# A change to a kernel

A Trainium2 kernel in Tile. Each change is traced through the code before it is run; then its result is given, and at the end why.

## The inputs

From the reference program:

~~~python
D_MODEL = 2048
BATCH = 1
SEQ = 1024
DEPTH = 2
POOL_WIDTH = D_MODEL // 2
POOL_WINDOWS = (2, 4, 8, 16)
POOL_GROUP = POOL_WIDTH // len(POOL_WINDOWS)
DIFF_WIDTH = D_MODEL // 2
DIFF_HEAD_DIM = 64
DIFF_HEADS = DIFF_WIDTH // (2 * DIFF_HEAD_DIM)
AB_WIDTH = POOL_WIDTH + DIFF_WIDTH
AB_IN = POOL_WIDTH + 3 * DIFF_WIDTH + AB_WIDTH
FOURIER_WIDTH = D_MODEL
FOURIER_GROUPS = 4
FOURIER_GROUP = FOURIER_WIDTH // FOURIER_GROUPS
C_IN = 2 * FOURIER_WIDTH
Q_BLOCK = 128
NORM_EPS = 1e-6
N_AB_LAYERS = (DEPTH + 1) // 2
N_C_LAYERS = DEPTH // 2
kernel_name = "hybrid_pool_diffattn_fourier_encoder"
_first_inputs = setup_inputs
~~~

The reference program's inputs, by name, type and shape:

~~~text
x: float32 [1, 1024, 2048]
c: float32 [1, 2048]
norm_w: float32 [2, 2048]
ada_w: float32 [2, 2048, 6144]
ada_b: float32 [2, 6144]
w_in_ab: float32 [1, 2048, 6144]
w_pool: float32 [1, 4, 256, 256]
pool_scale: float32 [1, 1024]
q_norm_w: float32 [1, 64]
k_norm_w: float32 [1, 64]
lambda_q1: float32 [1, 64]
lambda_k1: float32 [1, 64]
lambda_q2: float32 [1, 64]
lambda_k2: float32 [1, 64]
subln_w: float32 [1, 128]
w_out_ab: float32 [1, 2048, 2048]
w_in_c: float32 [1, 2048, 4096]
w_fourier: float32 [1, 4, 512, 512]
w_out_c: float32 [1, 2048, 2048]
~~~

## The kernel

This version passes the check below. Parts that the changes do not touch are left out, as marked.

~~~python
from contextlib import ExitStack
import numpy as np
import concourse.bass as bass
import concourse.tile as tile
from concourse import mybir
from concourse.masks import make_identity
from concourse._compat import with_exitstack
F32 = mybir.dt.float32
F32R = mybir.dt.float32r
I32 = mybir.dt.int32
AF = mybir.ActivationFunctionType
ALU = mybir.AluOpType
PSUM = bass.MemoryType.PSUM
DRAM = bass.MemoryType.DRAM
D = 2048
S = 1024
KT = 16
ADA_BUFS, T_BUFS = 3, 5
YA = 7
AHEAD = {2: 6, 5: 8, 7: 10, 9: 12, 12: 14}
BESIDE = 14
HEADS = 8
EPS = 1e-6
WINDOWS = (2, 4, 8, 16)
LAMBDA_INIT = 0.8 - 0.6
NP = 516
SEG = 258
AB_HALF = (36, 37, 38)
AB_START = (32, 33, 34, 35)
AB_ORDER = (35, 0, 1, 39, 2, 3, 4, 5, 6, 7) + tuple(
    t for j in range(8) for t in (8 + j, 16 + j, 24 + j)) + tuple(range(40, 48))
C_C, C_NW, C_AB, C_PS, C_QW, C_KW, C_SUB, C_LAM = 0, 16, 48, 144, 152, 153, 154, 155
N_COLS = 159
@with_exitstack
def encoder_trunk_kernel(ctx, tc, xT, cols, ada_ss, ada_rest, ab_half, ab_mid, ab_tail, ab_start, ab_rest, w_pool, ab_out,
                         c_start, c_gate, c_u, w4ab, w4mid, o_start, c_out,
                         t_edge, t_dist, t_cosc, t_sinc, t_alt, t_cosp, t_sinp, t_altp, out,
                         stop=99, dbg=None):
    nc = tc.nc
    P = 128
    def finish(**t):
        for n in t:
            if dbg and n in dbg:
                nc.sync.dma_start(dbg[n], t[n])
    dr = ctx.enter_context(tc.tile_pool(name="dr", bufs=1, space=DRAM))
    def scratch(name, shape):
        return dr.tile(shape, F32, name=name, tag=name)
    ya_d = scratch("ya_d", [8, P, S])
    ga_d = scratch("ga_d", [8, P, S])
    q_d = scratch("q_d", [HEADS, 4, P, 4, 256])
    k_d = scratch("k_d", [HEADS, P, 2, S])
    v_d = scratch("v_d", [HEADS, P, 2, S])
    gb_d = scratch("gb_d", [HEADS, P, S])
    xp_d = scratch("xp_d", [KT, P, S])
    yb_d = scratch("yb_d", [HEADS, P, S])
    x1_d = scratch("x1_d", [KT, P, S])
    sg_d = scratch("sg_d", [KT, P, S])
    heo_d = scratch("heo_d", [KT, P, S])
    m1_d = scratch("m1_d", [4, 2, P, 2, 2, 512])
    m1x_d = scratch("m1x_d", [4, P, 2, 512])
    yc_d = scratch("yc_d", [KT, P, S])
    yae_d = scratch("yae_d", [KT, P, NP])
    cst = ctx.enter_context(tc.tile_pool(name="cst", bufs=1))
    def const(name, shape, dt=F32):
        return cst.tile(shape, dt, name=name, tag=name)
    col = const("col", [P, N_COLS])
    nc.sync.dma_start(col, cols)
    edge = const("edge", [P, 4, 16])
    nc.sync.dma_start(edge, t_edge)
    ident = const("ident", [P, P])
    make_identity(nc, ident)
    ones = const("ones", [P, P])
    nc.vector.memset(ones, 1.0)
    ones_r = const("ones_r", [P, P], F32R)
    nc.vector.tensor_copy(ones_r, ones)
    blk_r = const("blk_r", [P, P], F32R)
    nc.vector.tensor_scalar(out=blk_r, in0=ones, scalar1=0.0, scalar2=None, op0=ALU.mult)
    for r in (slice(0, 64), slice(64, 128)):
        nc.vector.tensor_copy(blk_r[r, r], ones[r, r])
    eps_c = const("eps_c", [P, 1])
    nc.vector.memset(eps_c, EPS)
    shift = [const(f"shift{i}", [P, KT]) for i in range(2)]
    scale = [const(f"scale{i}", [P, KT]) for i in range(2)]
    gate = [const(f"gate{i}", [P, KT]) for i in range(2)]
    nc.scalar.preload_act_table_set("natural_log_exp_and_others")
    cact = const("cact", [P, KT])
    nc.scalar.activation(cact, col[:, C_C:C_C + 16], AF.Exp, scale=-1.0)
    nc.vector.tensor_scalar(out=cact, in0=cact, scalar1=1.0, scalar2=None, op0=ALU.add)
    nc.vector.reciprocal(out=cact, in_=cact)
    nc.vector.tensor_tensor(out=cact, in0=cact, in1=col[:, C_C:C_C + 16], op=ALU.mult)
    qw = const("qw", [P, HEADS])
    for h in range(HEADS):
        nc.vector.tensor_scalar(out=qw[:, h:h + 1], in0=col[:, C_QW:C_QW + 1],
                                scalar1=2.0 ** (h + 1 - 3), scalar2=None, op0=ALU.mult)
    subw = const("subw", [P, 1])
    nc.vector.tensor_scalar(out=subw, in0=col[:, C_SUB:C_SUB + 1], scalar1=1.0 - LAMBDA_INIT,
                            scalar2=None, op0=ALU.mult)
    neglam = const("neglam", [P, 1])
    wp = ctx.enter_context(tc.tile_pool(name="wp", bufs=3))
    py = ctx.enter_context(tc.tile_pool(name="py", bufs=16))
    def split(src, hi, lo, eng):
        nc.scalar.copy(hi, src)
        eng.tensor_tensor(out=lo, in0=src, in1=hi.bitcast(F32), op=ALU.subtract)
    def split_w(src, eng):
        n = src.shape[-1]
        wh = wp.tile([P, NP], F32R, name="wh", tag="wh")
        wl = wp.tile([P, NP], F32R, name="wl", tag="wl")
        split(src, wh[:, :n], wl[:, :n], eng)
        return wh, wl
    def load_w(src, eng=None):
        raw = wp.tile([P, 2, src.shape[-1]], F32, name="raw", tag="raw")
        nc.sync.dma_start(raw, src)
        for u in range(2):
            yield split_w(raw[:, u], eng or nc.gpsimd)
    H0, H1 = slice(0, 512), slice(512, 1024)
    PASSES = ((0, 0), (1, 0), (0, 1))
    def mm_k(ps, w, a, first, last, halves=(H0, H1), passes=PASSES):
        for i, j in passes:
            for hs in halves:
                nc.tensor.matmul(ps[:, hs], lhsT=w[i], rhs=a[j][:, hs],
                                 start=(first and i + j == 0), stop=(last and j == 1))
    def side_by_side(ps, w, a, first, last, halves, order=range(4)):
        for passes in (PASSES[:2], PASSES[2:]):
            for m in order[:len(ps)]:
                mm_k(ps[m], cols_of(w, m), a, first, last, halves[m], passes)
    def cols_of(w, j):
        return [p[:, 128 * j:128 * j + 128] for p in w]
    def stream(src, order=range(KT // 2)):
        for kc in order:
            for u, w in enumerate(load_w(src[kc])):
                yield 2 * kc + u, w
    def start_tiles(ps, weights, act, halves=((H0, H1),) * 4, ahead={}, first=True, count=KT):
        for n, (k, w) in enumerate(weights):
            a = act(k)
            side_by_side(ps, w, a, first and n == 0, n == count - 1, halves)
            if k in ahead:
                act(ahead[k])
    def m_tile(ps, chunks, act, halves=(H0, H1), first=True, last=True):
        k, k_n = 0, sum(src.shape[-1] // 64 for src in chunks)
        for src in chunks:
            for w in load_w(src):
                for j in range(src.shape[-1] // 128):
                    mm_k(ps, cols_of(w, j), act[k], first and k == 0, last and k == k_n - 1, halves)
                    k += 1
    class Halves:
        def __init__(self, *t):
            self.t = t
        def __getitem__(self, key):
            return self.t[key[1] is H1]
    def rsqrt_piece(r0, w, sums, count, hs):
        nc.scalar.activation(r0[:, hs], sums[:, hs], AF.Ln, bias=eps_c, scale=1.0 / count)
        nc.scalar.activation(r0[:, hs], r0[:, hs], AF.Exp, scale=-0.5)
        nc.scalar.activation(w[:, hs], r0[:, hs], AF.Square)
        nc.vector.scalar_tensor_tensor(out=w[:, hs], in0=sums[:, hs], scalar=count * EPS, in1=w[:, hs],
                                       op0=ALU.add, op1=ALU.mult)
        nc.vector.tensor_scalar(out=w[:, hs], in0=w[:, hs], scalar1=-0.5 / count, scalar2=1.5,
                                op0=ALU.mult, op1=ALU.add)
        nc.vector.tensor_tensor(out=r0[:, hs], in0=r0[:, hs], in1=w[:, hs], op=ALU.mult)
    def rsqrt_mean(pool, sums, count, tag="t"):
        r0 = pool.tile([P, S], F32, name="r0", tag=tag)
        w = pool.tile([P, S], F32, name="w", tag=tag)
        for hs in (H0, H1) if isinstance(sums, Halves) else (slice(0, S),):
            rsqrt_piece(r0, w, sums, count, hs)
        return r0
    def ada_chunk(acc, w, kc):
        for u in range(2):
            k, a = 2 * kc + u, acc[u % len(acc)]
            if k < len(acc):
                nc.vector.tensor_scalar(out=a, in0=w[:, u], scalar1=cact[:, k:k + 1], scalar2=None,
                                        op0=ALU.mult)
            else:
                nc.vector.scalar_tensor_tensor(out=a, in0=w[:, u], scalar=cact[:, k:k + 1],
                                               in1=a, op0=ALU.mult, op1=ALU.add)
    def column(pst, acc):
        for b in range(4):
            nc.tensor.matmul(pst[:, b:b + 1], lhsT=acc[:, 128 * b:128 * b + 128], rhs=ones[:, 0:1],
                             start=True, stop=True)
    def set_shift(i, k, n, pst):
        o = C_AB + 48 * i + k
        nc.vector.tensor_tensor(out=shift[i][:, k:k + n], in0=pst, in1=col[:, o:o + n], op=ALU.add)
    def set_scale(i, k, n, pst):
        o = C_AB + 48 * i + 16 + k
        s = scale[i][:, k:k + n]
        nc.vector.tensor_tensor(out=s, in0=pst, in1=col[:, o:o + n], op=ALU.add)
        nc.vector.scalar_tensor_tensor(out=s, in0=s, scalar=1.0,
                                       in1=col[:, C_NW + 16 * i + k:C_NW + 16 * i + k + n],
                                       op0=ALU.add, op1=ALU.mult)
    def set_gate(i, k, n, pst):
        o = C_AB + 48 * i + 32 + k
        nc.vector.tensor_tensor(out=gate[i][:, k:k + n], in0=pst, in1=col[:, o:o + n], op=ALU.add)
    px = ExitStack()
    pz = px.enter_context(tc.tile_pool(name="pz", bufs=16, reuse_waits="tile"))
    st, psx = ExitStack(), ExitStack()
    psp = psx.enter_context(tc.tile_pool(name="ps0", bufs=3, space=PSUM))
    sp = st.enter_context(tc.tile_pool(name="start", bufs=T_BUFS))
    nw_b = col[:, C_AB + 16:C_AB + 32]
    nc.vector.scalar_tensor_tensor(out=nw_b, in0=nw_b, scalar=1.0,
                                   in1=col[:, C_NW:C_NW + 16], op0=ALU.add, op1=ALU.mult)
    hs_r = [None] * KT
    ps = Halves(*[psp.tile([P, 512], F32, name="ps", tag="ps") for _ in range(2)])
    xs = []
    for k in range(KT):
        x = pz.tile([P, S], F32, name="x", tag="z")
        nc.sync.dma_start(x, xT[k])
        xs.append(x)
        sq = sp.tile([P, S], F32, name="sq", tag="t")
        nc.scalar.activation(sq, x, AF.Square)
        for hs in (H0, H1):
            nc.tensor.matmul(ps[:, hs], lhsT=ones, rhs=sq[:, hs], start=(k == 0), stop=(k == KT - 1))
    def ada_of(G):
        acc = [sp.tile([P, 512], F32, name=f"acc{i}", tag=f"acc{i}", bufs=2) for i in range(2)]
        for kc in range(8):
            w = sp.tile([P, 2, 512], F32, name="w", tag="ada", bufs=ADA_BUFS)
            nc.sync.dma_start(w, ada_ss[G, kc])
            ada_chunk(acc, w, kc)
        return acc[0], nc.vector.tensor_tensor(out=acc[0], in0=acc[0], in1=acc[1], op=ALU.add)
    ada0 = ada_of(0)
    with tc.issue_after(ada0[1].ins):
        rstd = rsqrt_mean(sp, ps, D)
    lam2 = const("lam2", [P, 2])
    for i in range(2):
        nc.vector.tensor_tensor(out=lam2[:, i:i + 1], in0=col[:, C_LAM + 2 * i:C_LAM + 2 * i + 1],
                                in1=col[:, C_LAM + 2 * i + 1:C_LAM + 2 * i + 2], op=ALU.mult)
    ps = psp.tile([P, 512], F32, name="col", tag="col", bufs=1)
    nc.tensor.matmul(ps[:, 0:2], lhsT=ones, rhs=lam2, start=True, stop=True)
    nc.scalar.activation(lam2, ps[:, 0:2], AF.Exp)
    nc.vector.tensor_tensor(out=neglam, in0=lam2[:, 1:2], in1=lam2[:, 0:1], op=ALU.subtract)
    nc.vector.tensor_scalar(out=neglam, in0=neglam, scalar1=-LAMBDA_INIT, scalar2=None, op0=ALU.add)
    def h_piece(k, x, hf, hh, hl, i, eng, mul, hs):
        mul.tensor_tensor(out=hf[:, hs], in0=x[:, hs], in1=rstd[:, hs], op=ALU.mult)
        for dst in (hh, hf):
            nc.scalar.activation(dst[:, hs], hf[:, hs], AF.Identity, scale=scale[i][:, k:k + 1],
                                 bias=shift[i][:, k:k + 1])
        eng.tensor_tensor(out=hl[:, hs], in0=hf[:, hs], in1=hh.bitcast(F32)[:, hs], op=ALU.subtract)
    def make_h(k, x, hf, i, pool, tag, eng, mul):
        hh = pool.tile([P, S], F32R, name="hh", tag=tag)
        hl = pool.tile([P, S], F32R, name="hl", tag=tag)
        h_piece(k, x, hf, hh, hl, i, eng, mul, slice(0, S))
        hs_r[k] = (hh, hl)
    def h_of(k):
        if hs_r[k] is None:
            G = k // 2
            acc, _ = ada0 if G == 0 else ada_of(G)
            pst = psp.tile([P, 512], F32, name="col", tag="col", bufs=1)
            column(pst, acc)
            for kk in (2 * G, 2 * G + 1):
                nc.scalar.activation(scale[0][:, kk:kk + 1], pst[:, 2 + kk % 2:3 + kk % 2], AF.Identity,
                                     scale=col[:, C_NW + kk:C_NW + kk + 1], bias=nw_b[:, kk:kk + 1])
                nc.scalar.activation(shift[0][:, kk:kk + 1], pst[:, kk % 2:1 + kk % 2], AF.Identity,
                                     bias=col[:, C_AB + kk:C_AB + kk + 1])
                hf = sp.tile([P, S], F32, name="hf", tag="t")
                make_h(kk, xs[kk], hf, 0, *((py, "y") if kk < 8 else (pz, "z")), nc.gpsimd,
                       nc.gpsimd if kk % 2 else nc.vector)
        return hs_r[k]
    def silu_out(dst, src, n=S):
        y = sp.tile([P, S], F32, name="sg", tag="t")
        nc.scalar.activation(y[:, :n], src, AF.Silu)
        nc.sync.dma_start(dst, y[:, :n])
    acc_ps = [psp.tile([P, S], F32, name="ps", tag="ps") for _ in AB_HALF]
    start_tiles(acc_ps, stream(ab_half, range(3)), h_of, ahead={0: 2, 2: 4}, count=6)
    parts = []
    for ps in acc_ps:
        parts.append(sp.tile([P, S], F32, name="part", tag="part", bufs=3))
        nc.scalar.copy(parts[-1], ps)
    acc_ps = [psp.tile([P, S], F32, name="ps", tag="ps") for _ in range(3)]
    acc_ps.append(psp.tile([P, 512], F32, name="psh", tag="psh", bufs=1))
    start_tiles(acc_ps, stream(ab_start), h_of, ((H0, H1),) * 3 + ((H0,),), AHEAD)
    for t, ps in zip(AB_START[:3], acc_ps):
        silu_out(ga_d[t - 32], ps)
    silu_out(ga_d[AB_START[3] - 32, :, H0], acc_ps[3], 512)
    for i, t in enumerate(AB_HALF):
        ps = psp.tile([P, S], F32, name="ps", tag="ps")
        m_tile(ps, [ab_mid[i], ab_tail[i]], hs_r[6:])
        nc.vector.tensor_tensor(out=parts[i], in0=ps, in1=parts[i], op=ALU.add)
        silu_out(ga_d[t - 32], parts[i])
    st.close()
    psx.close()
    pw = ExitStack()
    wk = pw.enter_context(tc.tile_pool(name="wk1", bufs=4, side="right", reuse_waits="tile"))
    def ada_work():
        for G in range(16):
            acc = wk.tile([P, 512], F32, name="acc", tag="acc", bufs=1)
            for kc in range(8):
                w = wk.tile([P, 2, 512], F32, name="adaw", tag="ada", bufs=2)
                nc.sync.dma_start(w, ada_rest[G, kc])
                ada_chunk([acc], w, kc)
                if kc % 3 == 2:
                    yield
            pst = psp.tile([P, S], F32, name="aux", tag="aux")
            column(pst, acc)
            part, k = G // 4, 4 * (G % 4)
            ((lambda *a: set_gate(0, *a)), (lambda *a: set_shift(1, *a)),
             (lambda *a: set_scale(1, *a)), (lambda *a: set_gate(1, *a)))[part](k, 4, pst[:, 0:4])
            yield
    pooled = {}
    def open_u(ps):
        u = wk.tile([P, 1040], F32, name="u", tag="t")
        nc.vector.memset(u[:, 0:8], 0.0)
        nc.vector.memset(u[:, 1032:1040], 0.0)
        nc.scalar.copy(u[:, 8:1032], ps)
        return u
    def evac_u(t, u):
        g, w = t // 2, WINDOWS[t // 2]
        s2 = wk.tile([P, 1040], F32, name="s2", tag="s2", bufs=1)
        nc.gpsimd.tensor_tensor(out=s2[:, 1:1039], in0=u[:, 0:1038], in1=u[:, 1:1039], op=ALU.add)
        win = s2
        if w >= 4:
            s4 = wk.tile([P, 1040], F32, name="s4", tag="t")
            nc.vector.tensor_tensor(out=s4[:, 2:1038], in0=s2[:, 1:1037], in1=s2[:, 3:1039], op=ALU.add)
            win = s4
        if w >= 8:
            nc.gpsimd.tensor_tensor(out=s2[:, 4:1036], in0=s4[:, 2:1034], in1=s4[:, 6:1038], op=ALU.add)
            win = s2
        if w >= 16:
            nc.vector.tensor_tensor(out=s4[:, 8:1032], in0=s2[:, 4:1028], in1=s2[:, 12:1036], op=ALU.add)
            win = s4
        p = wk.tile([P, S], F32, name="p", tag="t")
        nc.vector.scalar_tensor_tensor(out=p, in0=win[:, 8:1032], scalar=1.0 / w, in1=u[:, 8:1032],
                                       op0=ALU.mult, op1=ALU.subtract)
        for a, e in ((0, 0), (1016, 8)):
            nc.vector.tensor_tensor(out=p[:, a:a + 8], in0=win[:, 8 + a:16 + a],
                                    in1=edge[:, g, e:e + 8], op=ALU.mult)
            nc.vector.tensor_tensor(out=p[:, a:a + 8], in0=p[:, a:a + 8], in1=u[:, 8 + a:16 + a],
                                    op=ALU.subtract)
        ph = wk.tile([P, S], F32R, name="ph", tag="sh", bufs=2)
        pl = wk.tile([P, S], F32R, name="pl", tag="sl", bufs=2)
        split(p, ph, pl, nc.gpsimd)
        pooled[t] = (ph, pl)
        if t % 2 == 0:
            return None
        def product():
            raw = wk.tile([P, 512], F32, name="rp", tag="ada", bufs=2)
            nc.sync.dma_start(raw, w_pool[g])
            w = [wk.tile([P, 512], F32R, name=f"wpl{i}", tag=f"wpl{i}", bufs=1) for i in range(2)]
            split(raw, *w, nc.gpsimd)
            for d in range(2):
                y = wk.tile([P, S], F32, name="ga", tag="t")
                nc.sync.dma_start(y, ga_d[2 * g + d])
                po = psp.tile([P, S], F32, name="aux", tag="aux")
                for k in range(2):
                    mm_k(po, cols_of(w, 2 * k + d), pooled[t - 1 + k], k == 0, k == 1)
                c = C_PS + 2 * g + d
                nc.vector.scalar_tensor_tensor(out=y, in0=po, scalar=col[:, c:c + 1], in1=y,
                                               op0=ALU.mult, op1=ALU.mult)
                nc.sync.dma_start(ya_d[2 * g + d], y)
        return product
    def evac_qk(ps, w_col, store):
        sq = wk.tile([P, S], F32, name="sq", tag="t")
        nc.scalar.activation(sq, ps, AF.Square)
        sh = wk.tile([P, S], F32R, name="sh", tag="sh", bufs=2)
        sl = wk.tile([P, S], F32R, name="sl", tag="sl", bufs=2)
        split(sq, sh, sl, nc.vector)
        pn = psp.tile([P, S], F32, name="aux", tag="aux")
        for n, part in enumerate((sh, sl)):
            for hs in (H0, H1):
                nc.tensor.matmul(pn[:, hs], lhsT=blk_r, rhs=part[:, hs], start=(n == 0), stop=(n == 1))
        r = rsqrt_mean(wk, pn, 64)
        nc.vector.scalar_tensor_tensor(out=r, in0=ps, scalar=w_col, in1=r, op0=ALU.mult, op1=ALU.mult)
        sh = wk.tile([P, S], F32R, name="sh", tag="sh", bufs=2)
        sl = wk.tile([P, S], F32R, name="sl", tag="sl", bufs=2)
        split(r, sh, sl, nc.gpsimd)
        store(sh.bitcast(F32), sl.bitcast(F32))
    def store_q(h):
        def f(hi, lo):
            for j in range(2):
                for n, part in enumerate((hi, lo)):
                    for r in range(2):
                        nc.sync.dma_start(
                            q_d[h, :, 64 * r:64 * r + 64, 2 * j + n].rearrange("a p c -> p a c"),
                            part[64 * j:64 * j + 64].rearrange("p (a c) -> p a c", a=4))
        return f
    def store_k(h):
        def f(hi, lo):
            for j in range(2):
                for n, part in enumerate((hi, lo)):
                    nc.sync.dma_start(k_d[h, 64 * n:64 * n + 64, j], part[64 * j:64 * j + 64])
        return f
    def evac_v(h, ps):
        v = wk.tile([P, S], F32, name="v", tag="t")
        nc.scalar.copy(v, ps)
        pv = psp.tile([P, S], F32, name="aux", tag="aux")
        for t in range(8):
            nc.tensor.transpose(pv[:, 128 * t:128 * t + 128], v[:, 128 * t:128 * t + 128], ident)
        sh = wk.tile([P, S], F32R, name="sh", tag="sh", bufs=2)
        sl = wk.tile([P, S], F32R, name="sl", tag="sl", bufs=2)
        split(pv, sh, sl, nc.vector)
        nc.sync.dma_start(v_d[h, :, 0], sh.bitcast(F32))
        nc.sync.dma_start(v_d[h, :, 1], sl.bitcast(F32))
    last_silu = []
    def evac(t, ps):
        if t < 8:
            return evac_u(t, open_u(ps))
        if t < 16:
            evac_qk(ps, qw[:, t - 8:t - 7], store_q(t - 8))
        elif t < 24:
            evac_qk(ps, col[:, C_KW:C_KW + 1], store_k(t - 16))
        elif t < 32:
            evac_v(t - 24, ps)
        else:
            y = wk.tile([P, S], F32, name="sg", tag="t")
            last_silu[:] = [nc.scalar.activation(y, ps, AF.Silu).ins]
            nc.sync.dma_start(ga_d[t - 32] if t < 40 else gb_d[t - 40], y)
    psx = ExitStack()
    psp = psx.enter_context(tc.tile_pool(name="ps1", bufs=2, space=PSUM, reuse_waits="tile"))
    p2 = ExitStack()
    def head_load(h):
        kk = []
        for j in range(2):
            kk.append(pa.tile([P, S], F32R, name="k", tag="k", bufs=3))
            nc.gpsimd.dma_start(kk[j], k_d[h, :, j])
        return kk
    def q_load(h, pr):
        q = pa.tile([P, 4, 256], F32R, name="q", tag="q")
        nc.gpsimd.dma_start(q, q_d[h, pr])
        return q
    units = []
    def new_unit(u):
        h, t = divmod(u, 8)
        unit = dict(h=h, t=t, s=[], sm=pa.tile([P, 8], F32, name="sm", tag="sm", bufs=6))
        unit["k"] = head_load(h) if t == 0 else units[-1]["k"]
        unit["q"] = q_load(h, t // 2) if t % 2 == 0 else units[-1]["q"]
        units.append(unit)
    ada_it, later = ada_work(), None
    for n, t in enumerate(AB_ORDER):
        if t == 40:
            for _ in ada_it:
                pass
            pw.close()
            pa = p2.enter_context(tc.tile_pool(name="att1", bufs=2, side="right", reuse_waits="tile"))
            wk = pw.enter_context(tc.tile_pool(name="wk1b", bufs=3, side="right", reuse_waits="tile"))
        ps = psp.tile([P, S], F32, name="ps", tag="ps" if n else "aux")
        if n == 0:
            m_tile(ps, [ab_rest[n, 0], ab_rest[n, 1]], hs_r, (H1,))
            y = wk.tile([P, S], F32, name="sg", tag="t")
            nc.scalar.activation(y[:, 0:512], ps[:, H1], AF.Silu)
            nc.sync.dma_start(ga_d[t - 32, :, H1], y[:, 0:512])
        else:
            m_tile(ps, [ab_rest[n, 0], ab_rest[n, 1]], hs_r)
# ... lines 439 to 441 left out
        if t == 43:
            dist = pa.tile([P, 1920], F32, name="dist", tag="dist", bufs=1)
# ... lines 444 to 456 left out
    pb = px.enter_context(tc.tile_pool(name="att2", bufs=2, reuse_waits="tile"))
    pd = px.enter_context(tc.tile_pool(name="att0", bufs=2, side="right", reuse_waits="tile"))
    psx = ExitStack()
    psa = psx.enter_context(tc.tile_pool(name="ps2", bufs=1, space=PSUM, reuse_waits="tile"))
    def load_y(keep, ktag, pool, src, tag, eng=None):
        t = pool.tile([P, S], F32, name="yt", tag=tag)
        nc.sync.dma_start(t, src)
        yh = keep.tile([P, S], F32R, name="yh", tag=ktag)
        yl = keep.tile([P, S], F32R, name="yl", tag=ktag)
        split(t, yh, yl, eng or nc.gpsimd)
        return yh, yl
    def out_a():
        for m in range(BESIDE):
            w2 = list(load_w(ab_out[m, 0]))
            x = pd.tile([P, S], F32, name="xo", tag="xo", bufs=1)
            nc.sync.dma_start(x, xT[m])
            for hs in (H0, H1):
                po = psa.tile([P, 512], F32, name="po", tag="po", bufs=1)
# ... lines 475 to 485 left out
    def scores(unit, j):
        off = 896 - 128 * unit["t"]
        tq, sm = unit["t"] % 2, unit["sm"]
        pq = psa.tile([P, S], F32, name="pq", tag="pq", bufs=2)
# ... lines 490 to 493 left out
        e = pb.tile([P, S], F32, name=f"s{j}", tag=f"s{j}", bufs=3 - j)
# ... lines 495 to 506 left out
    def turn(unit, b):
        tq, a = unit["t"] % 2, unit["s"][0]
        qs = slice(128 * tq, 128 * tq + 128)
        pt = psa.tile([P, 4, P], F32, name="pt", tag="pt", bufs=2)
        for i in range(4):
            kt = 4 * b + i
            nc.tensor.transpose(pt[:, i], a[:, 128 * kt:128 * kt + 128], ident)
        split(pt, unit["th"][:, 4 * b:4 * b + 4, qs], unit["tl"][:, 4 * b:4 * b + 4, qs], nc.vector)
    def values(unit, b):
        if b == 0:
            unit["po"] = psa.tile([P, 256], F32, name="pav", tag="pav", bufs=1)
# ... lines 518 to 527 left out
    def head_norm(h, oc):
        sq = pd.tile([P, S], F32, name="sqo", tag="g", bufs=1)
        nc.scalar.activation(sq, oc, AF.Square, scale=2.0 ** -32)
        th = pb.tile([P, S], F32R, name="sqh", tag="nh", bufs=1)
        tl = pb.tile([P, S], F32R, name="sql", tag="nl", bufs=1)
        split(sq, th, tl, nc.gpsimd)
        yield
        pst = psa.tile([P, 512], F32, name="pst", tag="pav", bufs=1)
# ... lines 536 to 540 left out
        z = pa.tile([P, 6, 8], F32, name="z8", tag="z8", bufs=1)
        zi = pa.tile([P, 8], I32, name="zi", tag="zi", bufs=1)
# ... lines 543 to 558 left out
        zh = pa.tile([P, 8], F32R, name="zh", tag="zh", bufs=1)
        nc.vector.tensor_copy(zh, z[:, 4])
        nc.vector.tensor_tensor(out=z[:, 5], in0=z[:, 4], in1=zh.bitcast(F32), op=ALU.subtract)
        dh = pb.tile([P, 8, P], F32R, name="dh", tag="nh", bufs=1)
        dl = pb.tile([P, 8, P], F32R, name="dl", tag="nl", bufs=1)
        for dst, r in ((dh, zh.bitcast(F32)), (dl, z[:, 5])):
            nc.gpsimd.tensor_tensor(out=dst,
                                    in0=ident.rearrange("p (o n) -> p o n", o=1).broadcast_to([P, 8, P]),
                                    in1=r.rearrange("p (t o) -> p t o", o=1).broadcast_to([P, 8, P]),
                                    op=ALU.mult)
        yield
        g = pd.tile([P, S], F32, name="g", tag="g", bufs=1)
        nc.sync.dma_start(g, gb_d[h])
        nc.gpsimd.tensor_tensor(out=g, in0=oc, in1=g, op=ALU.mult)
        for b, hs in enumerate((H0, H1)):
            pr = psa.tile([P, 512], F32, name="pr", tag="pav", bufs=1)
# ... lines 575 to 577 left out
            if b == 0:
                yield
        nc.gpsimd.tensor_tensor(out=oc, in0=oc, in1=g, op=ALU.mult)
        nc.sync.dma_start(yb_d[h], oc)
        yield
    N = 8 * HEADS
    def open_unit(unit, last):
        h, t = unit["h"], unit["t"]
        if t == 0:
            unit["v"] = [pb.tile([P, S], F32R, name="v", tag="v", bufs=3) for _ in range(2)]
            for n in range(2):
                nc.gpsimd.dma_start(unit["v"][n], v_d[h, :, n])
            unit["oc"] = pa.tile([P, S], F32, name="oc", tag="t")
        else:
            unit["v"], unit["oc"] = last["v"], last["oc"]
        if t % 2 == 0:
            unit["th"] = pb.tile([P, 8, 256], F32R, name="th", tag="th")
            unit["tl"] = pb.tile([P, 8, 256], F32R, name="tl", tag="tl")
        else:
            unit["th"], unit["tl"] = last["th"], last["tl"]
    ya = [load_y(py, "y", pa, ya_d[k], "t", nc.gpsimd if k % 2 else nc.vector) for k in range(YA)]
    with tc.issue_after(last_silu[0]):
        ya += [load_y(py, "y", pa, ya_d[k], "t", nc.gpsimd if k % 2 else nc.vector) for k in range(YA, 8)]
    beside, spent, norm = out_a(), 0, []
    START, EACH, TAIL = 12, 9, (24, 30, 0)
    PASS, EVAC = 16, 150
    pace = dict(now=0, due=0, shut=0, done=0)
    def fill(n):
        pace["due"] = min(pace["due"] + n, 48 * BESIDE - pace["done"])
        while pace["due"] and pace["now"] >= pace["shut"]:
            next(beside, None)
            pace["due"] -= 1
            pace["done"] += 1
            pace["now"] += PASS
            if pace["done"] % 24 == 0:
                pace["shut"] = pace["now"] + EVAC
    def other(f, cost, *args):
        f(*args)
        pace["now"] += cost
# ... lines 617 to 651 left out
    pz = px.enter_context(tc.tile_pool(name="pz2", bufs=16, reuse_waits="tile"))
    pw = ExitStack()
    wk = pw.enter_context(tc.tile_pool(name="wk3", bufs=4, side="right", reuse_waits="tile"))
    psx = ExitStack()
    psp = psx.enter_context(tc.tile_pool(name="ps3", bufs=3, space=PSUM, reuse_waits="tile"))
    yb = [load_y(pz, "z", wk, yb_d[k], "t") for k in range(8)]
    pss = Halves(*[psp.tile([P, 512], F32, name="pss", tag="aux", bufs=2) for _ in range(2)])
    full = {m: psp.tile([P, S], F32, name="ps", tag="ps") for m in range(BESIDE, KT)}
    for m in full:
        m_tile(full[m], [ab_out[m, 0]], ya, last=False)
    def squares(t, hs):
        nc.vector.scalar_tensor_tensor(out=t.x[:, hs], in0=t.ps[:, hs], scalar=gate[0][:, t.m:t.m + 1],
                                       in1=t.x[:, hs], op0=ALU.mult, op1=ALU.add)
        nc.scalar.activation(t.sq[:, hs], t.x[:, hs], AF.Square)
        split(t.sq[:, hs], t.sh[:, hs], t.sl[:, hs], nc.vector)
    def sums(t, halves, first=False, last=False):
        for n, part in enumerate((t.sh, t.sl)):
            for hs in halves:
                nc.tensor.matmul(pss[:, hs], lhsT=ones_r, rhs=part[:, hs],
                                 start=(first and n == 0), stop=(last and n == 1))
    def products(t, w2, halves, ks=range(8)):
        for k in ks:
            mm_k(t.ps, cols_of(w2[k // 4], k % 4), yb[k], k == 0 and t.m < BESIDE, k == 7, halves)
    class Tile1:
        def __init__(self, m, pool, tag):
            self.m = m
            self.x = wk.tile([P, S], F32, name="x1", tag="t")
            nc.sync.dma_start(self.x, xp_d[m] if m < BESIDE else xT[m])
            self.sq = pool.tile([P, S], F32, name="sq", tag=tag)
            self.sh = wk.tile([P, S], F32R, name="sh", tag="sh", bufs=2)
            self.sl = wk.tile([P, S], F32R, name="sl", tag="sl", bufs=2)
    order = list(range(BESIDE, KT)) + list(range(BESIDE))
    for m in order[:-2]:
        t = Tile1(m, wk, "t")
        t.ps = full[m] if m in full else psp.tile([P, S], F32, name="ps", tag="ps")
# ... lines 687 to 690 left out
    tc.keep_in_program_order(nc.scalar.preload_act_table_set("natural_log_exp_and_others"))
    ta, tb = [Tile1(m, py, "y") for m in order[-2:]]
    ta.ps = psp.tile([P, S], F32, name="ps", tag="ps")
    tb.ps = Halves(*[psp.tile([P, 512], F32, name="ps", tag="ps") for _ in range(2)])
    weights = lambda t: list(load_w(ab_out[t.m, 1]))
    rstd = wk.tile([P, S], F32, name="r0", tag="t")
    r_w = py.tile([P, S], F32, name="w", tag="y")
    x_h = [py.tile([P, S], F32, name="xh", tag="y") for _ in range(6)]
    for k in range(3):
        nc.sync.dma_start(x_h[k], x1_d[k])
    hs_r = [None] * KT
    products(ta, weights(ta), (H0,))
    squares(ta, H0)
# ... lines 704 to 713 left out
    for k in range(3):
        hs_r[k] = [py.tile([P, S], F32R, name=n, tag="y") for n in ("hh", "hl")]
        h_piece(k, x_h[k], x_h[3 + k], *hs_r[k], 1, nc.gpsimd, nc.vector, H0)
    w2 = weights(tb)
    products(tb, w2, (H1,), range(6))
# ... lines 719 to 722 left out
    acc_ps = [psp.tile([P, S], F32, name="ps", tag="ps") for _ in range(3)]
    acc_ps.append(Halves(*[psp.tile([P, 512], F32, name="ps3", tag="aux", bufs=2) for _ in range(2)]))
    weights = stream(c_start)
    w_h = [next(weights)[1] for _ in range(3)]
    def gate_products(k, hs):
        side_by_side(acc_ps, w_h[k], hs_r[k], k == 0, False, ((hs,),) * 4, (0, 1, 3, 2))
# ... lines 729 to 736 left out
    def table(src, name):
        raw = wp.tile([P, 2, 256], F32, name="raw", tag="raw")
        nc.sync.dma_start(raw, src)
        hi = wk.tile([P, 2, 256], F32R, name=name + "h", tag=name + "h", bufs=1)
        lo = wk.tile([P, 2, 256], F32R, name=name + "l", tag=name + "l", bufs=1)
        split(raw, hi, lo, nc.vector)
        return hi, lo
    def channel_dft(g):
        mid = wk.tile([P, 512], F32, name="mid", tag="mid", bufs=1)
        nc.sync.dma_start(mid, w4mid[g:g + 1, :].broadcast_to([P, 512]))
        ra = wp.tile([P, 2, 512], F32, name="ra", tag="raw")
        nc.sync.dma_start(ra, w4ab[g, 0])
        rb = wp.tile([P, 2, 512], F32, name="rb", tag="raw")
        nc.sync.dma_start(rb, w4ab[g, 1])
        for par in range(2):
            f = wk.tile([P, 2, 512], F32, name="f", tag="t")
            nc.vector.tensor_tensor(out=f, in0=ra, in1=rb, op=ALU.add if par == 0 else ALU.subtract)
            w2 = [wk.tile([P, 2, 512], F32R, name=n, tag=n, bufs=2) for n in ("sh", "sl")]
# ... lines 755 to 759 left out
            for c, (tab, cs) in enumerate(tabs):
                if c == 2:
                    pm = []
                pm.append(psp.tile([P, 512], F32, name="pm", tag="aux", bufs=2))
# ... lines 764 to 770 left out
                m = wk.tile([P, 2, 512], F32, name="m", tag="t")[:, 0:nb]
# ... lines 772 to 779 left out
                sh = wk.tile([P, 2, 512], F32R, name="sh", tag="sh", bufs=2)[:, 0:nb]
                sl = wk.tile([P, 2, 512], F32R, name="sl", tag="sl", bufs=2)[:, 0:nb]
# ... lines 782 to 785 left out
    def load_table(par, tb, s, pool, tag):
        w = NP if par == 0 else 512
        raw = pool.tile([P, NP], F32, name="traw", tag=tag)
        nc.sync.dma_start(raw[:, :w], (t_cosp if par == 0 else t_sinp)[s])
        split(raw[:, :w], tb[0][:, s, :w], tb[1][:, s, :w], nc.gpsimd)
    mid_h = const("mid_h", [P, KT])
    def even_odd(k, hf):
        eo = wk.tile([P, S], F32, name="eo", tag="sl", bufs=2)
        nc.gpsimd.tensor_tensor(out=eo[:, 1:512], in0=hf[:, 1:512], in1=hf[:, 1023:512:-1], op=ALU.add)
        nc.gpsimd.tensor_tensor(out=eo[:, 513:1024], in0=hf[:, 1:512], in1=hf[:, 1023:512:-1],
                                op=ALU.subtract)
        nc.vector.tensor_copy(eo[:, 0:1024:512], hf[:, 0:1].broadcast_to([P, 2]))
        nc.vector.tensor_copy(mid_h[:, k:k + 1], hf[:, 512:513])
        nc.sync.dma_start(heo_d[k], eo)
    def h1_of(k):
        if hs_r[k] is None:
            x = wk.tile([P, S], F32, name="x1", tag="t")
            nc.sync.dma_start(x, x1_d[k])
            hf = wk.tile([P, S], F32, name="hf", tag="sh", bufs=2)
            make_h(k, x, hf, 1, *((py, "y") if k < 8 else (pz, "z")), nc.vector, nc.vector)
            even_odd(k, hf)
        return hs_r[k]
    def evac_g(m, ps):
        y = wk.tile([P, S], F32, name="sg", tag="t")
        for hs in (H0, H1) if isinstance(ps, Halves) else (slice(0, S),):
            nc.scalar.activation(y[:, hs], ps[:, hs], AF.Silu)
        nc.sync.dma_start(sg_d[m], y)
    for k in range(3):
        even_odd(k, x_h[3 + k])
    start_tiles(acc_ps, weights, h1_of, first=False, count=KT - 3)
    for m, ps in enumerate(acc_ps):
        evac_g(m, ps)
# ... lines 818 to 820 left out
    alt = wk.tile([P, 8], F32, name="alt", tag="alt", bufs=1)
    nc.sync.dma_start(alt, t_alt)
    p5x, pr = ExitStack(), ExitStack()
    for m in range(4, KT):
        if m in (6, 8, 10, 12):
            channel_dft(m // 2 - 3)
        if m == 13:
            pw.close()
            pt = p5x.enter_context(tc.tile_pool(name="p5t", bufs=1, side="right", reuse_waits="tile"))
            pn = pr.enter_context(tc.tile_pool(name="p5n", bufs=1, side="right", reuse_waits="tile"))
            wk = pw.enter_context(tc.tile_pool(name="wk3b", bufs=4, side="right", reuse_waits="tile"))
            tb = [pt.tile([P, 4, NP], F32R, name=f"tb{n}", tag=f"tb{n}") for n in range(2)]
            for i in range(4):
                load_table(0, tb, i, wk, "t")
            altp_f = wk.tile([P, NP], F32, name="altp_f", tag="t")
            nc.sync.dma_start(altp_f, t_altp)
            altp = pn.tile([P, NP], F32R, name="altp", tag="altp")
            nc.vector.tensor_copy(altp, altp_f)
            x256 = [pn.tile([P, 4, P], F32R, name=f"x256{n}", tag=f"x256{n}") for n in range(2)]
            x512 = [pn.tile([P, P], F32R, name=f"x512{n}", tag=f"x512{n}") for n in range(2)]
# ... lines 841 to 845 left out
        ps = psp.tile([P, S], F32, name="ps", tag="ps")
# ... lines 847 to 856 left out
    p5 = px.enter_context(tc.tile_pool(name="p5", bufs=2, reuse_waits="tile"))
    pc = pr.enter_context(tc.tile_pool(name="p5c", bufs=1, side="right", reuse_waits="tile"))
    psx, psr = ExitStack(), ExitStack()
    psu = psx.enter_context(tc.tile_pool(name="ps5", bufs=1, space=PSUM, reuse_waits="tile"))
    psp = psr.enter_context(tc.tile_pool(name="ps5c", bufs=2, space=PSUM, reuse_waits="tile"))
    def load_hx(par, i):
        raw = wp.tile([P, 2, 512], F32, name="hraw", tag="raw")
        nc.sync.dma_start(raw, heo_d[2 * i:2 * i + 2, :, 512 * par:512 * par + 512].rearrange("k p s -> p k s"))
        hh = py.tile([P, 2, 512], F32R, name="hh", tag="y")
        hl = py.tile([P, 2, 512], F32R, name="hl", tag="y")
        split(raw, hh, hl, nc.vector)
        return hh, hl
    def channels(par, hx, g, us, ends):
        nw = SEG if par == 0 else 256
        pu = [psu.tile([P, 512], F32, name=f"pu{s}", tag=f"pu{s}") for s in range(4)]
        if par == 0:
            acc = pc.tile([P, SEG], F32, name="acc5", tag="acc5")
        for i in range(8):
            raw = wp.tile([P, 2, 2, SEG], F32, name="uraw", tag="raw")
            nc.sync.dma_start(raw, c_u[g, i])
            f = p5.tile([P, 2, SEG], F32, name="uf", tag="uf", bufs=3)
            nc.vector.tensor_tensor(out=f[:, :, :nw], in0=raw[:, :, 0, :nw], in1=raw[:, :, 1, :nw],
                                    op=ALU.add if par == 0 else ALU.subtract)
            fh = wp.tile([P, 2, SEG], F32R, name="ufh", tag="wh")
            fl = wp.tile([P, 2, SEG], F32R, name="ufl", tag="wl")
            split(f[:, :, :nw], fh[:, :, :nw], fl[:, :, :nw], nc.gpsimd)
            hh, hl = hx[i]
            for s, u in ([(s, u) for s in range(4) for u in range(2)] if i == 7 else
# ... lines 885 to 887 left out
                for n, (w, a) in enumerate(((hh, fh), (hh, fl), (hl, fh))):
                    nc.tensor.matmul(pu[s][:, :nw], lhsT=w[:, u, ss], rhs=a[:, u, :nw],
                                     start=(k == 0 and n == 0), stop=(k == KT - 1 and n == 2))
            for u in range(2):
                k = 2 * i + u
# ... lines 893 to 899 left out
        uh = p5.tile([P, 4, SEG], F32R, name="uh", tag="uh", bufs=4)
        ul = p5.tile([P, 4, SEG], F32R, name="ul", tag="ul", bufs=4)
# ... lines 902 to 904 left out
        if par == 0:
            eh = pc.tile([P, SEG], F32R, name="eh", tag="eh", bufs=4)
            el = pc.tile([P, SEG], F32R, name="el", tag="el", bufs=4)
# ... lines 908 to 912 left out
    def spread(dst, src):
        return dst.rearrange("p (b n) -> p b n", b=2), src[:, :, 0:SEG]
    def positions(par, tb, stat, end, pool, name, bufs):
        if par == 0:
            pp = psp.tile([P, 2, 512], F32, name="pp", tag="pp")
            segs = ((pp[:, 0, 0:258], slice(0, 258)), (pp[:, 1, 0:258], slice(258, 516)))
        else:
            pp = psp.tile([P, 512], F32, name="pp", tag="pp")
# ... lines 921 to 926 left out
        ah = pool.tile([P, NP], F32R, name="ah", tag=name + "h", bufs=bufs)
        al = pool.tile([P, NP], F32R, name="al", tag=name + "l", bufs=bufs)
# ... lines 929 to 937 left out
    def mixed(par, tb, g, us, ends, more):
        parts = []
        for c in range(2):
            m1 = p5.tile([P, 2, 512], F32R, name="m1", tag="m1", bufs=3)
            nc.gpsimd.dma_start(m1, m1_d[g, par, :, :, c])
            cs = slice(128 * c, 128 * c + 128)
            a = positions(par, tb, lambda w, s: us[g][w][:, s, cs],
# ... lines 945 to 947 left out
        if par == 0:
            if g == 0:
                more.append(positions(par, tb, lambda w, s: x256[w][:, s], x512, pc, "a2", 1))
            m1x = pc.tile([P, 2, 512], F32R, name="m1x", tag="m1x")
            nc.gpsimd.dma_start(m1x, m1x_d[g])
            parts.append((lambda w, ds: m1x[:, w, ds], more[0]))
        for d in range(4):
            kd = 4 * g + d
            ds = slice(128 * d, 128 * d + 128)
            if par == 0:
                pp = psp.tile([P, 2, 512], F32, name="pp", tag="pp")
                segs = ((pp[:, 0, 0:258], slice(0, 258)), (pp[:, 1, 0:258], slice(258, 516)))
            else:
                pp = psp.tile([P, 512], F32, name="pp", tag="pp")
# ... lines 962 to 967 left out
            if par == 0:
                yt = p5.tile([P, NP], F32, name="yt", tag="t2", bufs=4)
                nc.scalar.copy(*spread(yt, pp))
                nc.sync.dma_start(yae_d[kd], yt)
            else:
                ye = more.tile([P, NP], F32, name="ye", tag="ye", bufs=3)
                nc.sync.dma_start(ye, yae_d[kd])
                y = more.tile([P, S], F32, name="sg", tag="sg", bufs=3)
                nc.sync.dma_start(y, sg_d[kd])
                dn = p5.tile([P, 512], F32, name="dn", tag="t2", bufs=4)
                if g == 3:
                    po, pp = pp, p5.tile([P, 512], F32, name="yo", tag="t2", bufs=4)
# ... lines 980 to 982 left out
                nc.vector.tensor_tensor(out=y[:, 0:512], in0=y[:, 0:512], in1=dn, op=ALU.mult)
                nc.gpsimd.tensor_tensor(out=y[:, 1023:511:-1], in0=y[:, 1023:511:-1], in1=ye[:, 1:513],
                                        op=ALU.mult)
                if g == 3:
                    yh = py.tile([P, S], F32R, name="yh", tag="y")
                    yl = py.tile([P, S], F32R, name="yl", tag="y")
                    split(y, yh, yl, nc.gpsimd)
                    y1[kd] = (yh, yl)
                else:
                    nc.sync.dma_start(yc_d[kd], y)
            yield
    def run(gen, n=-1):
        while n and next(gen, gen) is not gen:
            n -= 1
    y1 = [None] * KT
    us, ends, a256, hx = [], [], [], []
    for i in range(8):
# ... lines 1000 to 1010 left out
    pc = pr.enter_context(tc.tile_pool(name="p5s", bufs=1, side="right", reuse_waits="tile"))
    psp = psr.enter_context(tc.tile_pool(name="ps5s", bufs=4, space=PSUM, reuse_waits="tile"))
    us = []
    tb = [pt.tile([P, 4, NP], F32R, name=f"tb{n}", tag=f"tb{n}") for n in range(2)]
# ... lines 1015 to 1029 left out
    for kd in range(2):
        y1[kd] = load_y(py, "y", pc, yc_d[kd], f"yr{kd}", nc.vector)
    run(o)
    px.close()
# ... lines 1034 to 1040 left out
    py6 = px.enter_context(tc.tile_pool(name="py6", bufs=16, reuse_waits="tile"))
    p6 = px.enter_context(tc.tile_pool(name="p6", bufs=4, reuse_waits="tile"))
    psx = ExitStack()
    psp = psx.enter_context(tc.tile_pool(name="ps6", bufs=4, space=PSUM, reuse_waits="tile"))
    def y_of(k):
        if y1[k] is None:
            y1[k] = load_y(*((py, "y") if k < 4 else (py6, "y")), p6, yc_d[k], "ty", nc.vector)
        return y1[k]
    def evac_o(m, ps):
        x = p6.tile([P, S], F32, name="x", tag="t")
        nc.sync.dma_start(x, x1_d[m])
        nc.vector.scalar_tensor_tensor(out=x, in0=ps, scalar=gate[1][:, m:m + 1], in1=x,
                                       op0=ALU.mult, op1=ALU.add)
        nc.sync.dma_start(out[m], x)
    acc_ps = [psp.tile([P, S], F32, name="ps", tag="ps") for _ in range(4)]
    start_tiles(acc_ps, stream(o_start, (0, 1, 6, 7, 2, 3, 4, 5)), y_of)
    for m, ps in enumerate(acc_ps):
        evac_o(m, ps)
    for m in range(4, KT):
        ps = psp.tile([P, S], F32, name="ps", tag="ps")
# ... lines 1061 to 1064 left out
def _tiles(w, order):
    w = w.reshape(2, 8, 128, -1, 128)[:, :, :, list(order)]
    return np.ascontiguousarray(w.transpose(3, 0, 2, 1, 4)).reshape(len(order), 2, 128, 2, 512)
def _start(w, order):
    w = w.reshape(-1, 2, 128, w.shape[1] // 128, 128)[:, :, :, list(order)]
    w = w.reshape(-1, 2, 128, 128 * len(order))
    return np.ascontiguousarray(w.transpose(0, 2, 1, 3))
def _columns(v):
    return np.asarray(v).reshape(-1, 128).T
# ... lines 1074 to 1097 left out
    live = (k <= 512)
# ... lines 1099 to 1104 left out
def layouts(x, c, norm_w, ada_w, ada_b, w_in_ab, w_pool, pool_scale, q_norm_w, k_norm_w,
            lambda_q1, lambda_k1, lambda_q2, lambda_k2, subln_w, w_out_ab, w_in_c, w_fourier, w_out_c):
    a = {}
    a["xT"] = np.ascontiguousarray(np.asarray(x)[0].T).reshape(KT, 128, S)
    pad = lambda v: np.concatenate([np.asarray(v)[0], np.zeros(64, np.float32)])[:, None]
    a["cols"] = np.ascontiguousarray(np.concatenate(
# ... lines 1111 to 1149 left out
NAMES = ("xT", "cols", "ada_ss", "ada_rest", "ab_half", "ab_mid", "ab_tail", "ab_start", "ab_rest", "w_pool", "ab_out", "c_start", "c_gate",
         "c_u", "w4ab", "w4mid", "o_start", "c_out", "t_edge", "t_dist", "t_cosc", "t_sinc", "t_alt", "t_cosp",
         "t_sinp", "t_altp")
def kernel(**inputs):
    import concourse.bacc as _bacc
    from concourse.bass_utils import run_bass_kernel_spmd as _run
    arrays = layouts(**inputs)
    nc = _bacc.Bacc("TRN2", target_bir_lowering=False, num_devices=1)
    args = [nc.dram_tensor(n + "_in", arrays[n].shape, F32, kind="ExternalInput").ap() for n in NAMES]
    out = nc.dram_tensor("outT", (KT, 128, S), F32, kind="ExternalOutput").ap()
    with tile.TileContext(nc) as tc:
        encoder_trunk_kernel(tc, *args, out)
    r = _run(nc, [{n + "_in": arrays[n] for n in NAMES}], core_ids=[0])
    return np.ascontiguousarray(r.results[0]["outT"].reshape(D, S).T).reshape(1, S, D)
~~~

## The check

Each version is built for the chip and then run in the instruction-level simulator with its race detector on. The run must end, and the outputs must be finite and agree with the reference within bounds. A version can fail by a data race, a semaphore race, a deadlock, NaN or inf, wrong values, a read of memory that it has not written, or a refusal by the build. The simulator fills memory that was never written with NaN and refuses most reads of bytes that still belong to an earlier tile. Tile gives a tile its slot at its first write; tiles of one tag take their slots in the order in which the code first writes them, while other ready work may be reordered; a deadlock over slots is found when the kernel is built.

## Change 1, to the kernel above

~~~diff
--- before.py
+++ after.py
@@ -15,7 +15,7 @@
 D = 2048
 S = 1024
 KT = 16
-ADA_BUFS, T_BUFS = 3, 5
+ADA_BUFS, T_BUFS = 5, 3
 YA = 7
 AHEAD = {2: 6, 5: 8, 7: 10, 9: 12, 12: 14}
 BESIDE = 14
@@ -248,7 +248,7 @@
                                      scale=col[:, C_NW + kk:C_NW + kk + 1], bias=nw_b[:, kk:kk + 1])
                 nc.scalar.activation(shift[0][:, kk:kk + 1], pst[:, kk % 2:1 + kk % 2], AF.Identity,
                                      bias=col[:, C_AB + kk:C_AB + kk + 1])
-                hf = sp.tile([P, S], F32, name="hf", tag="t")
+                hf = xs[kk] if kk < KT - 1 else sp.tile([P, S], F32, name="hf", tag="t")
                 make_h(kk, xs[kk], hf, 0, *((py, "y") if kk < 8 else (pz, "z")), nc.gpsimd,
                        nc.gpsimd if kk % 2 else nc.vector)
         return hs_r[k]
~~~

### Trace

1. The diff, in order.
 - Hunk 1: `ADA_BUFS, T_BUFS = 5, 3`. Pool `start` (`sp`) gives tag `ada` 5 slots instead of 3, and its default, used by tag `t`, drops from 5 to 3.
 - Hunk 2: in `h_of`, `hf` becomes `xs[kk]` (pool `pz`, tag `z`, 16 slots) for kk 0 to 14. kk = 15 keeps a `t` tile.

2. Space. A `t` tile is [128, 1024] F32, 4096 bytes per partition. An `ada` tile is [128, 2, 512] F32, also 4096 bytes. Before: 3 + 5 = 8 slots; after: 5 + 3 = 8, so 32768 bytes both times. The other tags of `sp` (`acc0`, `acc1`, `part`) state their own `bufs`. The later `tag="ada", bufs=2` belongs to `wk`.

3. Do three `t` slots suffice for the statistics? The `sq` tiles are written by ScalarE and read by two matmuls each; k = 0, 1, 2 fill the slots, k = 3 takes one when the matmuls of k = 0 are done, and so on to k = 15. Nothing there needs a fourth. Then `rsqrt_mean` takes `r0` and `w`. `w` is last read by the final multiply into `r0`; `r0` stays as `rstd`. So one slot is held and two are free.

4. Who takes `t` afterwards? The former sixteen `hf` tiles shrink to one, kk = 15, from `h_of(14)`, called by `AHEAD` at k = 12. Then come the `silu_out` tiles, four after the ab_start tiles and three for `AB_HALF`. Could `hf` for 15 or a `sg` tile wait on `rstd` in a circle? `hf` needs one slot while `rstd` holds one; two are free. Even were slots taken in rotation, `sq` uses indices 0–15, `r0` 16 (slot 1), `w` 17 (slot 2), `hf` 18 (slot 0), and the first `sg` 19 lands on slot 1, freed after the multiply of kk = 15, which needs no `sg`. No circle.

5. Does anything still want the raw x? Its readers are `AF.Square`, traced in the loop before, and `make_h(kk, xs[kk], ...)`. The guard `if hs_r[k] is None` makes each pair run once; `hs_r[kk]` is set by `make_h`. `out_a` and `Tile1` load `xT` from DRAM again. Overwriting x therefore loses nothing that is read later.

6. The in-place arithmetic, kk = 0. `mul.tensor_tensor(out=hf[:, hs], in0=x[:, hs], in1=rstd[:, hs])` has output and in0 equal element for element, on VectorE for even kk, GpSimd for odd. The Trainium skill says `tensor_tensor` has no 2-port mode, so VectorE's overlapping-halves hazard does not arise, and exact identity is not a shifted overlap. On GpSimd each core handles its own 16 partitions. Next `hh` is written from `hf`, then `hf` from itself, then `hl = hf - hh`. This order gives the same values as with a separate `hf`; Tile orders the accesses between engines. `x`, `rstd`, `hf`, `hh` and `hl` are F32 or F32R in SBUF, start at partition 0, and have length 1024.

7. Slots of tag `z`. The sixteen x tiles fill it. `hh`, `hl` of kk ≥ 8 need releases, and x now lives until the subtraction of its own kk. Requests in order:
 - kk = 8 needs x0, x1; their subtractions belong to kk 0 and 1, done earlier, and their `hh`/`hl` are in `py`, whose 16 slots hold exactly eight pairs.
 - kk = 12 needs x8, x9.
 - kk = 14 needs x12, x13; x13 ends with the subtraction of 13, whose `hl` took x11.
 - kk = 15 needs both x14 and x15 released for `hh` and `hl`.

8. Is kk = 15 a self-wait? With `hf` equal to x15, the first write of `hl` would wait for its own reader. The conditional `kk < KT - 1` sends 15 to a `t` tile, so x15's last access is the multiply, before `hl`. x14 is released by subtraction 14, which needs a slot for `hl` 14 and ScalarE work of 14 that precedes `hh` 15. The chain ends. GpSimd may run multiply 15 before subtraction 14 without harm: it needs only x15, `rstd` and a `t` slot.

9. Five `ada` slots: eight loads per group, each read by two VectorE operations. Loads 0–4 run ahead, load 5 waits for `ada_chunk` 0. `acc0` and `acc1` keep 2 slots. More prefetch adds no new wait.

10. Weighing. No printed line yields a fault. The riskiest access is the write of `hl` for kk = 15 into the last x slot; `kk < KT - 1` closes it. The forecast is a pass.

Verdict before the run: it passes the check (chance of passing: 95 in 100).

### Result

The version passed the check.

## Why change 1 passed

A near version deadlocked:

~~~text
DeadlockException: Deadlock detected!
Tile hl_1187 (needed by I-1191, InstTensorTensor from kernel.py::234) is waiting for a slot of tag 'z' of pool 'pz' (bufs=16); all of that tag's slots are held by hh_1043, hh_1051, hh_1178, hh_1186, hh_827, hh_835, hh_935, hh_943, hl_1044, hl_1052, hl_1179, hl_828, hl_836, hl_936, hl_944, x_226.
Tile wh_1306 (needed by I-1308, InstTensorCopy from kernel.py::102) is waiting for a slot of tag 'wh' (without tag= or offset=, a tile's tag is its name) of pool 'wp' (bufs=3); all of that tag's slots are held by wh_1244, wh_1284, wh_1294.
[cut]
~~~

From that version to this one:

~~~diff
--- before.py
+++ after.py
@@ -249,5 +249,6 @@
                 nc.scalar.activation(shift[0][:, kk:kk + 1], pst[:, kk % 2:1 + kk % 2], AF.Identity,
                                      bias=col[:, C_AB + kk:C_AB + kk + 1])
-                make_h(kk, xs[kk], xs[kk], 0, *((py, "y") if kk < 8 else (pz, "z")), nc.gpsimd,
+                hf = xs[kk] if kk < KT - 1 else sp.tile([P, S], F32, name="hf", tag="t")
+                make_h(kk, xs[kk], hf, 0, *((py, "y") if kk < 8 else (pz, "z")), nc.gpsimd,
                        nc.gpsimd if kk % 2 else nc.vector)
         return hs_r[k]
~~~

The place nearest to breaking is `hl` of kk = 15. Pool `pz` has 16 slots of tag `z`, all filled first by the sixteen x tiles. From kk = 8 on, each `hh` and `hl` needs an x slot to be released: kk = 8 takes two, and kk = 15 the last two. With `hf = xs[kk]`, an x tile lives until `hl = hf - hh` of its own kk. For kk = 15 that would make `hl`'s first write wait for the tile that the same instruction reads.

The near version passed `xs[kk]` for every kk. Its message shows this: I-1191, an InstTensorTensor, needs a slot for hl_1187, while the slots are held by eight `hh`, seven `hl` and x_226. That x is x15: I-1191 reads x15 and has not run, so x15 still holds its slot, and the list names only one x. The second wait, wh_1306 in `wp`, is likely downstream, behind products that need the missing `hl`.

`hf = xs[kk] if kk < KT - 1 else sp.tile(...)` prevents it. x15 is then last read by the multiply into `hf`, before `hl`. The three `t` slots allow it: `rstd` holds one, two are free. The rule, that a tile gets its slot at its first write and a slot is free only after its holder's last access, comes from the stated check and the message.

The trace in hindsight. The forecast was right. Step 8 decided it, with the slot count of step 7: it named the self-wait at kk = 15 and the condition that removes it, and the near version's message shows that wait. The recount agrees: eight pairs for kk 0 to 7 fill `py`, and eight pairs for kk 8 to 15 need all 16 `z` slots. Step 4's rotation (16, 17, 18, 19 modulo 3 gives 1, 2, 0, 1) also holds. The pass settles, in the build and the simulator, the open points on three `t` slots, five `ada` slots and the in-place multiply; no run on a chip is shown. No step rested on left-out lines.

To carry over. When a scratch tile is replaced by writing in place into an input tile whose slots the outputs reuse, check the last trip: an instruction whose output needs the slot of the tile it reads waits on itself.
